# A change to a kernel

A Trainium2 kernel in raw Bass. Each change is traced through the code before it is run; then its result is given, and at the end why.

## The inputs

From the reference program:

~~~python
D_MODEL = 2048
BATCH = 1
SEQ = 256
DEPTH = 1
CHUNK = 64
Q_BLOCK = 128
MLA_HEADS = 16
QK_NOPE = 128
QK_ROPE = 64
V_HEAD = D_MODEL // MLA_HEADS
Q_LORA = 512
KV_LORA = 256
ROPE_THETA = 10000.0
CONV_CH = 1024
CONV_WIDTH = 31
MEM_LEN = 256
MEM_HEADS = 4
MEM_HEAD_DIM = D_MODEL // MEM_HEADS
D_FF = ((-(-8 * D_MODEL // 3)) + 255) // 256 * 256
N_IN = Q_LORA + KV_LORA + QK_ROPE + 2 * CONV_CH + 2 * D_MODEL
EPS = 1e-6
NEG_INF = -1e30
kernel_name = "hybrid_mla_conformer_gated_block"
_drawn_inputs = setup_inputs
def setup_inputs(seed: int = 0) -> dict:
    key = jax.random.key(seed)
    ks = jax.random.split(key, 32)
    f32 = jnp.float32
    L = DEPTH
    def w(k, shape, fan_in):
        return jax.random.normal(k, shape, f32) * (fan_in ** -0.5)
    def gain(k, shape):
        return 1.0 + 0.02 * jax.random.normal(k, shape, f32)
    def bias(k, shape):
        return 0.02 * jax.random.normal(k, shape, f32)
    x = jax.random.normal(ks[0], (BATCH, SEQ, D_MODEL), f32)
    mem = jax.random.normal(ks[1], (BATCH, MEM_LEN, D_MODEL), f32)
    offset = jax.random.randint(ks[2], (BATCH, 1), 0, 4096, dtype=jnp.int32)
    positions = (offset + jnp.arange(SEQ, dtype=jnp.int32)[None, :]).astype(jnp.int32)
    return {
        "x": x,
        "mem": mem,
        "positions": positions,
        "norm_mix": gain(ks[3], (L, D_MODEL)),
        "w_in": w(ks[4], (L, D_MODEL, N_IN), D_MODEL),
        "b_conv_in": bias(ks[5], (L, 2 * CONV_CH)),
        "norm_cq": gain(ks[6], (L, Q_LORA)),
        "w_uq": w(ks[7], (L, Q_LORA, MLA_HEADS * (QK_NOPE + QK_ROPE)), Q_LORA),
        "norm_ckv": gain(ks[8], (L, KV_LORA)),
        "w_ukv": w(ks[9], (L, KV_LORA, MLA_HEADS * (QK_NOPE + V_HEAD)), KV_LORA),
        "w_dw": w(ks[10], (L, CONV_WIDTH, CONV_CH), CONV_WIDTH),
        "b_dw": bias(ks[11], (L, CONV_CH)),
        "ln_conv_g": gain(ks[12], (L, CONV_CH)),
        "ln_conv_b": bias(ks[13], (L, CONV_CH)),
        "w_pw2": w(ks[14], (L, CONV_CH, D_MODEL), CONV_CH),
        "b_pw2": bias(ks[15], (L, D_MODEL)),
        "w_o": w(ks[16], (L, D_MODEL, D_MODEL), D_MODEL),
        "norm_cross": gain(ks[17], (L, D_MODEL)),
        "norm_mem": gain(ks[18], (L, D_MODEL)),
        "w_q_mem": w(ks[19], (L, D_MODEL, D_MODEL), D_MODEL),
        "w_kv_mem": w(ks[20], (L, D_MODEL, 2 * D_MODEL), D_MODEL),
        "w_o_mem": w(ks[21], (L, D_MODEL, D_MODEL), D_MODEL),
        "norm_ffn": gain(ks[22], (L, D_MODEL)),
        "w_gate": w(ks[23], (L, D_MODEL, D_FF), D_MODEL),
        "w_up": w(ks[24], (L, D_MODEL, D_FF), D_MODEL),
        "w_down": w(ks[25], (L, D_FF, D_MODEL), D_FF),
        "norm_final": gain(ks[26], (D_MODEL,)),
    }
def setup_inputs(seed=0):
    import zlib
    import numpy as np
    out = dict(_drawn_inputs(seed))
    spreads = {}
    factors = {'norm_mix': 6.791,
     'b_conv_in': 7.061,
     'norm_cq': 8.0,
     'norm_ckv': 8.0,
     'b_dw': 3.741,
     'ln_conv_g': 6.968,
     'ln_conv_b': 7.746,
     'b_pw2': 4.701,
     'norm_cross': 8.0,
     'norm_mem': 8.0,
     'norm_ffn': 4.021,
     'norm_final': 2.896}
    for name, (base, spread) in spreads.items():
        noise = np.random.default_rng([zlib.crc32(name.encode()), seed]).standard_normal(out[name].shape)
        drawn = base * np.exp(spread * noise) if base else spread * noise
        out[name] = __import__('jax').numpy.asarray(drawn.astype(out[name].dtype))
    for name, factor in factors.items():
        out[name] = (out[name] * factor).astype(out[name].dtype)
    return out
~~~

## The kernel

This version passes the check below. Parts that the changes do not touch are left out, as marked.

~~~python
import math
from contextlib import ExitStack
import numpy as np
import concourse.bass as bass
from concourse import mybir
F32 = mybir.dt.float32
F32R = mybir.dt.float32r
I32 = mybir.dt.int32
ACT = mybir.ActivationFunctionType
ALU = mybir.AluOpType
AX = mybir.AxisListType
ds = bass.ds
P = 128
TOK = 256
NB = TOK // P
D = 2048
DK = D // P
CH = 512
Q_LORA, KV_LORA, ROPE, NOPE, VH = 512, 256, 64, 128, 128
HEADS, PAIRS = 16, 8
CONV_CH, TAPS = 1024, 31
CT = CONV_CH // P
# ... lines 23 to 25 left out
EPS = 1e-6
# ... lines 27 to 31 left out
RING = 4
TW = 1024
# ... lines 34 to 37 left out
T_A, T_B, T_C = 0, 16, 48
T_E, T_D, T_F = 144, 208, 224
# ... lines 40 to 50 stand in the diff
ROW, _n = {}, 0
for _name, _rows in VECS:
# ... lines 53 to 71 stand in the diff
            return stack.enter_context(nc.sbuf_tensor(name, shape, dt))
# ... lines 73 to 79 stand in the diff
        mask = sb(ctx, "mask", [P, HALF])
        row_bc = sb(ctx, "row_bc", [P, D])
# ... lines 82 to 92 left out
        mean_sq = sb(ctx, "mean_sq", [P, 8, NB])
# ... lines 94 to 101 left out
        bn2 = sb(ctx, "bn2", [P, NB, 2])
        xs = sb(ctx, "xs", [P, NB, D])
# ... lines 104 to 109 stand in the diff
        cqT = [sb(early, f"cqT{j}", [P, 4, TOK], F32R) for j in range(2)]
        ckvT = [sb(early, f"ckvT{j}", [P, 2, TOK], F32R) for j in range(2)]
# ... lines 112 to 123 left out
        ln_tok = sb(early, "ln_tok", [P, NB, CONV_CH])
# ... lines 125 to 148 left out
        sc = ctx.enter_context(nc.psum_tensor("sc", [P, 2, CH], F32))
        ov = ctx.enter_context(nc.psum_tensor("ov", [P, CH], F32))
        xt = ctx.enter_context(nc.psum_tensor("xt", [P, CH], F32))
        raw_full = [sem(f"raw_full{s}") for s in range(RING)]
        hi_done = sem("hi_done")
        lo_done = sem("lo_done")
        tile_done = sem("tile_done")
# ... lines 156 to 158 left out
        turned = sem("turned")
        turned_hi = sem("turned_hi")
        turned_out = [sem(f"turned_out{s}") for s in range(2)]
        square_sum = sem("square_sum")
# ... lines 163 to 175 stand in the diff
        kr_ready = sem("kr_ready")
        kr_step = sem("kr_step")
# ... lines 178 to 203 left out
        def vcol(name, k):
            return vecT[:, ds(k + ROW[name], 1)] if not isinstance(k, int) else \
                vecT[:, ROW[name] + k:ROW[name] + k + 1]
# ... lines 207 to 212 stand in the diff
        @block.sync
        def _(sp):
            def tile(base, t, src, kt, n, ahead=0):
                s = t % RING
                if ahead >= 0 and not (isinstance(base, int) and base + t < RING):
                    sp.wait_ge(lo_done, base + (t + ahead - RING + 1))
# ... lines 219 to 235 stand in the diff
                for t in range(16):
# ... lines 237 to 271 left out
        def _(pe):
# ... lines 273 to 294 left out
            def turn_group(q, bank, blocks):
                if not (isinstance(q, int) and q == 0):
                    pe.wait_ge(turned_out[bank], q)
                for j, src in enumerate(blocks):
                    ins = turn(tp[:, bank, j * P:(j + 1) * P], src, ident[:, :])
                ins.then_inc(turned, 1)
# ... lines 301 to 308 left out
            def keep_busy(n):
                for _ in range(n):
                    mm(ov[:, 0:P], ident[:, :], ident[:, :], start=True, stop=True)
            def head_products():
                def passes(a, w, k, first, end):
                    for b in range(NB):
# ... lines 315 to 326 stand in the diff
                passes(0, w_lo, 0, False, False)
# ... lines 328 to 360 stand in the diff
                for b in range(NB):
                    if pos == 0:
                        pe.wait_ge(acc_free[b], 1)
                    for k in range(2):
                        n = COL_U - COL_KV
                        hi = mixT[0][:, 2 * pos + k, b * P:(b + 1) * P]
                        lo = mixT[1][:, 2 * pos + k, b * P:(b + 1) * P]
# ... lines 368 to 378 left out
            for c in range(4):
                for t in range(8):
# ... lines 381 to 384 left out
                    if t == 3 and c == 0:
                        pe.wait_ge(kr_ready, 1)
# ... lines 387 to 392 stand in the diff
                    turn_group(q, 0, [q_tok[:, b, h, 0:NOPE] for h in range(2) for b in range(NB)])
# ... lines 394 to 438 left out
            def gate_and_pair(i, first, last=False):
# ... lines 440 to 445 left out
                if first:
                    operand_ready(Q_CQ)
# ... lines 448 to 460 stand in the diff
                    pe.wait_ge(acc_free[b], chunk)
                    for k in range(2):
                        hi, lo = (ckvT[j][:, k, b * P:(b + 1) * P] for j in range(2))
# ... lines 464 to 471 left out
            def tile_products(base, t, pos, n_tiles, lhs, k0, kt, n, chunk):
# ... lines 473 to 487 left out
                ins.then_inc(tile_done, 1)
            gate_and_pair(0, True)
            with pe.Fori(1, PAIRS - 1) as i:
# ... lines 491 to 509 stand in the diff
                    products(c * 8 + T_E, t, 8, mixT, 2 * t, 2, CH, c + C_E)
# ... lines 511 to 654 left out
        def _(act):
# ... lines 656 to 667 left out
            def turned_hi_part(g, count, dst, gain=None, scale=1.0):
                act.wait_ge(turned, count)
                if gain is None:
                    fn(dst[0].rearrange("p k t -> p (k t)"), tp[:, g, :], ACT.Copy, scale=scale)\
                        .then_inc(turned_hi, 1)
                else:
                    for k in range(2):
                        ins = fn(dst[k], tp[:, g, k * TOK:(k + 1) * TOK], ACT.Copy, scale=gain[k])
                    ins.then_inc(turned_hi, 1)
            def sum_squares(n, norm, b, c, src, scale=None):
                if not (isinstance(n, int) and n == 0):
                    act.wait_ge(square_sum, n)
                kw = {} if scale is None else {"scale": scale}
                fn(junk[:, 0:src.shape[-1]], src, ACT.Square,
                   accum_out=sq[:, norm, b, cols(c, 1)], **kw).then_inc(square_sum, 1)
            tables = [0]
            def load_table(function):
                if tables[0]:
# ... lines 686 to 710 stand in the diff
                        acc_full(b, C_A, 8)
                        fn(stage[:, b, :], acc[:, b, :], ACT.Copy, scale=rfac[:, R_X, b:b + 1]).then_inc(stage_full, 1)
                        sum_squares(Z_CQ + b, R_CQ, b, 0, acc[:, b, :], rfac[:, R_X, b:b + 1])
                        act.wait_ge(square_sum, Z_CQ + b + 1)
# ... lines 715 to 733 stand in the diff
                if t == 7:
                    act.wait_ge(turned, 2 * Q_CQ + 2)
                    for b in range(NB):
                        acc_full(b, C_A + 1, 16)
                        fn(stage[:, b, 0:COL_U - COL_KV], acc[:, b, 0:COL_U - COL_KV], ACT.Copy,
                           scale=rfac[:, R_X, b:b + 1]).then_inc(stage_full, 1)
# ... lines 740 to 751 left out
            for c in range(4):
                for t in range(8):
# ... lines 754 to 765 left out
                    if c == 0 and t == 2:
                        turned_hi_part(0, 2 * Q_CKV + 1, [ckvT[0][:, k, :] for k in range(2)],
                                       gain=[vcol("norm_ckv", k) for k in range(2)])
                    if c == 0 and t == 4:
                        act.wait_ge(turned, 2 * Q_CKV + 2)
                        fn(krT[:, :], tp[:, 1, 0:TOK], ACT.Copy).then_inc(turned_out[1], 1)
                    if c == 2 and t == 2:
                        act.wait_ge(half_r_ready, 2)
                        sigmoid_turned(0, Q_B + 1)
# ... lines 775 to 782 stand in the diff
                    if not (isinstance(p, int) and p == 0):
                        act.wait_ge(scores_ready, 2 * p)
                    fn(qnT[:, :, :].rearrange("p h t -> p (h t)"), tp[:, 0, :], ACT.Copy).then_inc(turned_out[0], 1)
                    act.wait_ge(turned, 2 * q + 2)
                    fn(knT[:, :, :].rearrange("p h t -> p (h t)"), tp[:, 1, :], ACT.Copy).then_inc(turned_out[1], 1)
                if t == 1:
                    act.wait_ge(qr_turned, p + 1)
                    fn(qrT[:, :], xt[:, 0:TOK], ACT.Copy).then_inc(qr_out, 1)
                if t == 3:
                    act.wait_ge(max_ready, 2 * p + 2)
                    for h in range(2):
                        for b, (at, keys) in enumerate(((0, P), (P, TOK))):
                            fn(probs[:, h, at:at + keys], probs[:, h, at:at + keys], ACT.Exp,
                               bias=negmax[:, b, h:h + 1], accum_out=rowsum[:, b, h:h + 1]).then_inc(exp_done, 1)
                if t == 5:
                    act.wait_ge(probs_turned, p + 1)
                    if not (isinstance(p, int) and p == 0):
                        act.wait_ge(pv_done, p)
                    fn(probsT[:, :, :], sc[:, :, 0:HALF], ACT.Copy).then_inc(probs_out, 1)
            def gate_and_pair(i, first, last=False):
                for t in range(12):
# ... lines 804 to 818 left out
                    if t == 10:
                        if not first:
                            act.wait_ge(pv_done, i)
                        for b in range(NB):
                            acc_full(b, i * 3 + (C_C + 2), i * 12 + (T_C + 12))
                            fn(kv_tok[:, b, :, :].rearrange("p h d -> p (h d)"), acc[:, b, :], ACT.Copy,
                               scale=rfac[:, R_CKV, b:b + 1]).then_inc(kv_ready, 1)
# ... lines 826 to 829 left out
                    if first and t == 2:
                        act.wait_ge(g_ready, 1)
                        sigmoid_turned(1, Q_B + 3)
# ... lines 833 to 843 stand in the diff
                gate_and_pair(i, False)
            gate_and_pair(PAIRS - 1, False, last=True)
            def to_stage(chunk, last_tile, fills, before, norm):
                act.wait_ge(turned, before)
# ... lines 848 to 862 left out
            for t in range(8):
                if t == 7:
                    act.wait_ge(r_ready, R_MEM + 1)
                    to_stage(C_E, T_E + 8, 2 * S_K, 2 * (Q_B + 4), R_MEM)
                split_hi(T_E, t + 4)
# ... lines 868 to 881 stand in the diff
                for t in range(8):
# ... lines 883 to 1047 left out
        def _(dve):
# ... lines 1049 to 1059 left out
            def turned_lo_part(g, count, dst, gain=None, scale=1.0):
                dve.wait_ge(turned_hi, count)
                if gain is None:
                    V.scalar_tensor_tensor(out=dst[1][0].rearrange("p k t -> p (k t)"), in0=tp[:, g, :], scalar=scale,
                                           in1=dst[0][0].rearrange("p k t -> p (k t)").bitcast(F32),
                                           op0=ALU.mult, op1=ALU.subtract).then_inc(turned_out[g], 1)
                else:
                    for k in range(2):
                        ins = V.scalar_tensor_tensor(out=dst[1][k], in0=tp[:, g, k * TOK:(k + 1) * TOK],
                                                     scalar=gain[k], in1=dst[0][k].bitcast(F32),
                                                     op0=ALU.mult, op1=ALU.subtract)
                    ins.then_inc(turned_out[g], 1)
            sums = [0]
            def mean_square(norm, n, parts, count):
                dve.wait_ge(square_sum, count)
                if parts > 1:
                    V.tensor_reduce(ssum[:, norm, :], sq[:, norm, :, 0:parts], AX.X, ALU.add).then_inc(sums_step, 1)
                    sums[0] += 1
                    dve.wait_ge(sums_step, sums[0])
                    src = ssum[:, norm, :]
# ... lines 1080 to 1118 stand in the diff
                                       gain=[vcol("norm_cq", 2 * g + k) for k in range(2)])
            def glu_input(c, q):
                for g in range(2):
                    dve.wait_ge(turned, 2 * q + g + 1)
# ... lines 1123 to 1134 left out
            for c in range(4):
                for t in range(8):
# ... lines 1137 to 1139 left out
                    if c == 0 and t == 2:
                        turned_lo_part(0, H_CKV + 1, [[ckvT[j][:, k, :] for k in range(2)] for j in range(2)],
                                       gain=[vcol("norm_ckv", k) for k in range(2)])
                    if c == 1 and t == 2:
                        glu_input(0, Q_B)
                    if c == 2 and t == 3:
# ... lines 1146 to 1153 stand in the diff
                    a = conv[:, cols(j, 1), :].rearrange("p o t -> p (o t)")
                    wt = wdwT[:, cols(j, 1), w:w + 1].rearrange("p o t -> p (o t)")
                    if w == 0:
                        ins = V.tensor_scalar(a, u, wt, vcol("b_dw", j), ALU.mult, ALU.add)
# ... lines 1158 to 1161 left out
            def attention(t, p, q):
                if t == 2:
                    dve.wait_ge(scores_ready, 2 * p + 2)
                    if not (isinstance(p, int) and p == 0):
                        dve.wait_ge(probs_turned, p)
                    for h in range(2):
                        ins = V.scalar_tensor_tensor(out=probs[:, h, :], in0=sc[:, h, 0:HALF], scalar=MLA_SCALE,
                                                     in1=mask[:, :], op0=ALU.mult, op1=ALU.add)
                    ins.then_inc(scores_read, 1)
                    dve.wait_ge(scores_read, p + 1)
                    for b, (at, keys) in enumerate(((0, P), (P, TOK))):
                        V.tensor_reduce(negmax[:, b, :], probs[:, :, at:at + keys], AX.X, ALU.max, negate=True)\
                            .then_inc(max_ready, 1)
                if t == 3:
                    dve.wait_ge(exp_done, 4 * p + 4)
                    V.reciprocal(rowinv[:, :, :], rowsum[:, :, :]).then_inc(inv_ready, 1)
                if t == 7:
                    dve.wait_ge(pv_done, p + 1)
                    g = gates[:, :, cols(p * (2 * VH), 2 * VH)]
                    V.scalar_tensor_tensor(out=g, in0=g, scalar=1.0,
                                           in1=ov[:, :].rearrange("p (b n) -> p b n", b=NB),
                                           op0=ALU.add, op1=ALU.mult).then_inc(gated_step, 1)
                    dve.wait_ge(gated_step, p + 1)
                    dve.wait_ge(inv_ready, p + 1)
                    for b in range(NB):
                        gb = gates[:, b, cols(p * (2 * VH), 2 * VH)].rearrange("p (h d) -> p h d", h=2)
                        ins = V.tensor_tensor(gb, gb,
                                              rowinv[:, b, :, None].broadcast_to([P, 2, VH]), ALU.mult)
                    ins.then_inc(branch_a, 1)
# ... lines 1191 to 1193 left out
            def gate_and_pair(i, first, last=False):
# ... lines 1195 to 1200 stand in the diff
                        dve.wait_ge(wdw_ready, 1)
# ... lines 1202 to 1213 stand in the diff
            gate_and_pair(0, True)
            with dve.Fori(1, PAIRS - 1) as i:
# ... lines 1216 to 1219 left out
            def late_taps(c, t):
                order = [(half, EARLY_TAPS + w) for half in range(2) for w in range(LATE)]
                lo, hi = (min(len(order), n * 3) for n in (t, t + 1))
                for n in range(lo, hi):
                    half, w = order[n]
# ... lines 1225 to 1239 stand in the diff
            with dve.Fori(1, 4) as c:
# ... lines 1241 to 1472 left out
        def _(gp):
            G = nc.gpsimd
            G.memset(ident[:, :], 0.0).then_inc(ident_made, 1)
            gp.wait_ge(ident_made, 1)
# ... lines 1477 to 1482 stand in the diff
            steps = [0]
            def step(ins):
                steps[0] += 1
                ins.then_inc(trig_step, 1)
                gp.wait_ge(trig_step, steps[0])
# ... lines 1488 to 1507 left out
            for part in (c2, c3):
                step(G.tensor_scalar(trig[:, :, :, :], turns[:, :, :, :], part, None, ALU.mult))
                step(G.tensor_tensor(resid[:, :, :, :], resid[:, :, :, :], trig[:, :, :, :], ALU.subtract))
            step(G.tensor_scalar(resid[:, 1, :, :], resid[:, 1, :, :], math.pi / 2, None, ALU.add))
# ... lines 1512 to 1526 stand in the diff
                G.tensor_tensor(rfac[:, norm, :], mean_sq[:, norm, :], minus_half[:, :], ALU.pow).then_inc(r_ready, 1)
            def rope(src, dst, heads, wait, before, done):
# ... lines 1529 to 1535 left out
                G.tensor_tensor(b2, src[1], tab(1), ALU.mult).then_inc(wait, 1)
                gp.wait_ge(wait, before + 1)
                G.tensor_tensor(dst[0], a1, b1, ALU.subtract)
# ... lines 1539 to 1548 stand in the diff
            key = [stage[:, :, KV_LORA + 32 * k:KV_LORA + 32 * k + 32][:, :, None, :] for k in range(2)]
            rope(key, [qr_tok[:, :, 0:1, 32 * k:32 * k + 32] for k in range(2)], 1, kr_step, 0, None)\
                .then_inc(kr_step, 1)
            gp.wait_ge(kr_step, 2)
            G.tensor_copy(qr_tok[:, :, 1, :], qr_tok[:, :, 0, :]).then_inc(kr_ready, 1)
# ... lines 1554 to 1568 left out
            query_rope(0, True)
# ... lines 1570 to 1576 stand in the diff
            row_factor(R_LN)
            def keep_x(c, fills):
                at = gp.snap(c * CH) if not isinstance(c, int) else c * CH
                gp.wait_ge(stage_full, fills)
# ... lines 1581 to 1595 left out
            for c in range(3):
                gp.wait_ge(square_sum, Z_J + 2 * c + 2)
                at = slice(c * CH, (c + 1) * CH)
                G.tensor_tensor(xs[:, :, at], xs[:, :, at], row_bc[:, None, at].broadcast_to([P, NB, CH]),
                                ALU.mult).then_inc(gained, 1)
            for b in range(NB):
                gp.wait_ge(ms_ready, R_FIN + 1 + b)
                G.tensor_tensor(rfac[:, R_FIN, b:b + 1], mean_sq[:, R_FIN, b:b + 1], minus_half[:, b:b + 1], ALU.pow)\
# ... lines 1604 to 1621 stand in the diff
    program(nc, *args)
    r = _run(nc, [arrays], core_ids=[0])
    return r.results[0]["out_0_dram"]
~~~

## The check

Each version is built for the chip and then run in the instruction-level simulator with its race detector on. The run must end, and the outputs must be finite and agree with the reference within bounds. A version can fail by a data race, a semaphore race, a deadlock, NaN or inf, wrong values, a read of memory that it has not written, or a refusal by the build. The simulator fills memory that was never written with NaN and refuses most reads of bytes that still belong to an earlier tile.

## Change 1, to the kernel above

~~~diff
--- before.py
+++ after.py
@@ -40,11 +40,12 @@
 T_G, T_H, T_I, T_J = 256, 288, 320, 496
 T_END = 592
 C_A, C_B, C_C, C_E, C_D, C_F, C_G, C_H, C_I, C_J = 0, 2, 6, 30, 38, 42, 46, 50, 54, 76
-Q_X, Q_CQ, Q_CKV, Q_B, Q_C, Q_M0, Q_LAST, Q_M1 = 0, 4, 5, 6, 10, 17, 19, 20
-Q_K, Q_D, Q_F, Q_G, Q_H = 22, 26, 30, 31, 35
-H_X, H_CQ, H_CKV, H_M0, H_M1, H_D, H_F, H_H = 0, 8, 10, 11, 15, 19, 27, 29
+Q_CQ, Q_CKV, Q_B, Q_C, Q_LAST = 0, 1, 2, 6, 13
+Q_K, Q_D, Q_F, Q_G, Q_H = 14, 18, 22, 23, 27
+H_CQ, H_CKV, H_D, H_F, H_H = 0, 2, 3, 11, 13
 S_A, S_B, S_K, S_D, S_F, S_G, S_H, S_I = 0, 2, 6, 10, 14, 18, 22, 26
-Z_X, Z_CQ, Z_CKV, Z_MEM, Z_F, Z_H, Z_J = 0, 8, 10, 12, 20, 28, 36
+Z_CQ, Z_CKV, Z_F, Z_H, Z_J = 0, 2, 4, 12, 20
+G_X, G_MEM = 0, 8
 R_X, R_CQ, R_CKV, R_MEM, R_LN, R_CROSS, R_FFN, R_FIN = range(8)
 VECS = [("norm_mix", 16), ("norm_cross", 16), ("norm_mem", 16), ("norm_ffn", 16),
         ("b_conv_in", 16), ("norm_cq", 4), ("norm_ckv", 2), ("b_dw", 8), ("ln_conv_g", 8), ("ln_conv_b", 8)]
@@ -53,19 +54,14 @@
     ROW[_name] = _n
     _n += _rows
 NVEC = _n
-def program(nc, x, mem, positions, norm_mix, w_in, b_conv_in, norm_cq, w_uq, norm_ckv, w_ukv, w_dw,
-            b_dw, ln_conv_g, ln_conv_b, w_pw2, b_pw2, w_o, norm_cross, norm_mem, w_q_mem, w_kv_mem,
-            w_o_mem, norm_ffn, w_gate, w_up, w_down, norm_final, out):
+def program(nc, x, xT, memT, positions, vecs, w_in, w_uq, w_ukv, w_dwT, w_pw2, b_pw2, w_o, w_q_mem, w_kv_mem,
+            w_o_mem, w_gate, w_up, w_down, norm_final, out):
     def kview(w):
         return w.rearrange("o (k p) n -> (o p) k n", p=P)
     win_v, wuq_v, wukv_v, wpw_v, wo_v = map(kview, (w_in, w_uq, w_ukv, w_pw2, w_o))
     wq_v, wkv_v, wom_v, wg_v, wu_v, wd_v = map(kview, (w_q_mem, w_kv_mem, w_o_mem, w_gate, w_up, w_down))
     x_v = x.rearrange("o (b p) d -> (o p) b d", p=P)
-    mem_v = mem.rearrange("o (b p) d -> (o p) b d", p=P)
     out_v = out.rearrange("o (b p) d -> (o p) b d", p=P)
-    vec_dram = dict(norm_mix=norm_mix, norm_cross=norm_cross, norm_mem=norm_mem, norm_ffn=norm_ffn,
-                    b_conv_in=b_conv_in, norm_cq=norm_cq, norm_ckv=norm_ckv, b_dw=b_dw,
-                    ln_conv_g=ln_conv_g, ln_conv_b=ln_conv_b)
     ctx = ExitStack()
     with ctx:
         def sb(stack, name, shape, dt=F32):
@@ -73,7 +69,7 @@
         def sem(name):
             return ctx.enter_context(nc.semaphore(name))
         ident = sb(ctx, "ident", [P, P])
-        vec_rows = sb(ctx, "vec_rows", [P, P])
+        ones = sb(ctx, "ones", [P, 1])
         vecT = sb(ctx, "vecT", [P, NVEC])
         half_bg = sb(ctx, "half_bg", [P, CT])
         wdwT = sb(ctx, "wdwT", [P, CT, 32])
@@ -104,6 +100,10 @@
         raw = sb(ctx, "raw", [P, RING, TW])
         w_hi = sb(ctx, "w_hi", [P, RING, TW], F32R)
         w_lo = sb(ctx, "w_lo", [P, RING, TW], F32R)
+        xs_k = xs[:, :, :].rearrange("p b d -> p (b d)").rearrange("p (k t) -> p k t", t=TOK)
+        sq_age = ExitStack()
+        sqT = sb(sq_age, "sqT", [P, DK, TOK])
+        sq_age.close()
         early = ExitStack()
         gates = sb(early, "gates", [P, NB, 2 * D])
         mixT = [sb(early, f"mixT{j}", [P, DK, TOK], F32R) for j in range(2)]
@@ -163,13 +163,14 @@
         ms_ready = sem("ms_ready")
         r_ready = sem("r_ready")
         x_in = [sem(f"x_in{c}") for c in range(4)]
-        x_head, hi_head, lo_head = sem("x_head"), sem("hi_head"), sem("lo_head")
-        mem_in, x_back, mix_in, vec_in, wdw_in, pos_in, row_in, gain_in = (sem(n) for n in
-            ("mem_in", "x_back", "mix_in", "vec_in", "wdw_in", "pos_in", "row_in", "gain_in"))
+        x_head, raw_head, hi_head, lo_head = sem("x_head"), sem("raw_head"), sem("hi_head"), sem("lo_head")
+        mem_in, x_back, vec_in, wdw_in, pos_in, row_in, gain_in = (sem(n) for n in
+            ("mem_in", "x_back", "vec_in", "wdw_in", "pos_in", "row_in", "gain_in"))
+        op_hi, op_lo, sq_done, sq_added, sq_out = (sem(n) for n in
+            ("op_hi", "op_lo", "sq_done", "sq_added", "sq_out"))
         ident_made, consts_made, freq_made, zeros_made = (sem(n) for n in
             ("ident_made", "consts_made", "freq_made", "zeros_made"))
-        vec_turned, vec_ready, wdw_turned, wdw_ready = (sem(n) for n in
-            ("vec_turned", "vec_ready", "wdw_turned", "wdw_ready"))
+        wdw_ready = sem("wdw_ready")
         trig_step, angles_ready, trig_ready = sem("trig_step"), sem("angles_ready"), sem("trig_ready")
         sums_step = sem("sums_step")
         half_r_ready = sem("half_r_ready")
@@ -207,6 +208,7 @@
         def cols(start, n):
             return slice(start, start + n) if isinstance(start, int) else ds(start, n)
         flat = "p f b j -> p (f b j)"
+        wdw_raw = ln_tok[:, 0, 0:CT * TAPS].rearrange("p (j w) -> p j w", w=TAPS)
         def down_tile(t):
             return (2 * t, 2) if t < 16 else (16 + t, 1) if t < 20 else (2 * t - 4, 2)
         block = ctx.enter_context(nc.Block())
@@ -219,17 +221,20 @@
                 dst = raw[:, s, 0:kt * n].rearrange("p (k n) -> p k n", k=kt)
                 sp.dma_start(dst, src).then_inc(raw_full[s], 16)
             def x_piece(lo, hi, done):
-                sp.dma_start(xs[:, :, lo:hi], x_v[:, :, lo:hi]).then_inc(done, 16)
-            x_piece(0, TOK, x_head)
+                sp.dma_start(xs_k[:, lo:hi, :], xT[:, lo:hi, :]).then_inc(done, 16)
+            sp.dma_start(raw[:, 0, 0:CH], win_v[:, 0, 0:CH]).then_inc(raw_head, 16)
+            x_piece(0, 2, x_head)
             for t in range(16):
                 if t in (2, 4, 6):
-                    x_piece(t * TOK, (t + 2) * TOK, x_in[t // 2])
-                if t < 8:
+                    x_piece(2 * t, 2 * t + 4, x_in[t // 2])
+                if t == 0:
+                    sp.dma_start(raw[:, 0, CH:TW], win_v[:, 1, 0:CH]).then_inc(raw_full[0], 16)
+                elif t < 8:
                     tile(T_A, t, win_v[:, 2 * t:2 * t + 2, 0:CH], 2, CH)
                 else:
                     tile(T_A, t, win_v[:, 2 * t - 16:2 * t - 14, COL_KV:COL_U], 2, COL_U - COL_KV)
                 if t == 0:
-                    x_piece(TOK, CH, x_in[0])
+                    x_piece(2, 4, x_in[0])
             with sp.Fori(0, 2) as i:
                 col_a = sp.snap(i * CH + COL_U)
                 col_g = sp.snap(i * CH + (COL_U + CONV_CH))
@@ -315,12 +320,12 @@
                         ins = mm(acc[:, b, :], mixT[a][:, k, b * P:(b + 1) * P], w[:, 0, k * CH:(k + 1) * CH],
                                  start=first, stop=end)
                     return ins
-                pe.wait_ge(turned_hi, 1)
+                pe.wait_ge(op_hi, 1)
                 pe.wait_ge(hi_head, 1)
                 passes(0, w_hi, 0, True, False)
                 pe.wait_ge(hi_done, 1)
                 passes(0, w_hi, 1, False, False)
-                pe.wait_ge(turned_out[0], 1)
+                pe.wait_ge(op_lo, 1)
                 passes(1, w_hi, 0, False, False)
                 passes(1, w_hi, 1, False, False)
                 pe.wait_ge(lo_head, 1)
@@ -328,33 +333,22 @@
                 pe.wait_ge(lo_done, 1)
                 passes(0, w_lo, 1, False, False).then_inc(tile_done, 1)
             pe.wait_ge(ident_made, 2)
-            keep_busy(5)
-            pe.wait_ge(mix_in, 16)
-            turn(xt[:, 0:DK], vec_rows[0:DK, :], ident[0:DK, 0:DK]).then_inc(vec_turned, 1)
-            def turn_x(g, q):
-                turn_group(q, g % 2, [xs[:, b, (2 * g + k) * P:(2 * g + k + 1) * P]
-                                      for k in range(2) for b in range(NB)])
-            pe.wait_ge(x_head, 16)
-            turn_x(0, 0)
-            keep_busy(5)
-            pe.wait_ge(x_in[0], 16)
-            turn_x(1, 0)
+            keep_busy(17)
+            def add_squares(n):
+                pe.wait_ge(sq_added, n + 1)
+                for b in range(NB):
+                    for k in range(4):
+                        ins = mm(xt[:, b:b + 1], sqT[:, k, b * P:(b + 1) * P], ones[:, :], start=k == 0, stop=k == 3)
+                ins.then_inc(sq_out, 1)
+            pe.wait_ge(consts_made, 2)
             for t in range(8):
                 if t == 0:
                     head_products()
                 else:
-                    pe.wait_ge(turned_out[t % 2], t // 2 + 1)
+                    pe.wait_ge(op_lo, t + 1)
                     products(T_A, t, 8, mixT, 2 * t, 2, CH, C_A)
-                if t + 2 < 8:
-                    if t % 2 == 0:
-                        pe.wait_ge(x_in[t // 2 + 1], 16)
-                    turn_x(t + 2, t // 2 + 1)
-            pe.wait_ge(vec_in, 16 * (len(VECS) - 1))
-            turn(xt[:, P:P + NVEC], vec_rows[0:NVEC, :], ident[0:NVEC, 0:NVEC]).then_inc(vec_turned, 1)
-            pe.wait_ge(wdw_in, 16)
-            for j in range(CT):
-                ins = turn(sc[:, 0, 32 * j:32 * j + TAPS], ln_tok[0:TAPS, 0, j * P:(j + 1) * P], ident[0:TAPS, 0:TAPS])
-            ins.then_inc(wdw_turned, 1)
+                if t == 6:
+                    add_squares(0)
             for t in range(8, 16):
                 pos = t - 8
                 pe.wait_ge(lo_done, t + 1)
@@ -387,6 +381,8 @@
                         turn_group(Q_CKV, 1, [qr_tok[:, b, :, :].rearrange("p h d -> p (h d)") for b in range(NB)])
                     if t == 1 and c > 0:
                         turn_stage(Q_B + c - 1, 2 * (S_B + c))
+                    if t == 7 and c == 3:
+                        add_squares(1)
             def attention(t, p, q):
                 if t == 0:
                     pe.wait_ge(q_ready, 2 * p + 2)
@@ -448,13 +444,7 @@
                     pe.wait_ge(turned_out[0], Q_CKV + 1)
                 for t in range(2):
                     tile_products(i * 12 + T_C, 8 + t, t, 2, cqT, 2 * t, 2, UQ, i * 3 + (C_C + 1))
-                    if last and t == 0:
-                        turn_x(0, Q_M0)
-                        turn_x(1, Q_M0)
                 kv_products(i * 12 + T_C, i * 3 + (C_C + 2))
-                if last:
-                    turn_x(2, Q_M0 + 1)
-                    turn_x(3, Q_M0 + 1)
             def kv_products(base, chunk):
                 pe.wait_ge(lo_done, base + 12)
                 for b in range(NB):
@@ -491,19 +481,12 @@
                 gate_and_pair(i, False)
             gate_and_pair(PAIRS - 1, False, last=True)
             for t in range(8):
-                pe.wait_ge(turned_out[t % 2], (Q_M0 + t // 2 if t < 4 else Q_M1 + t // 2 - 2) + 1)
+                pe.wait_ge(op_lo, G_MEM + t + 1)
                 products(T_E, t, 8, mixT, 2 * t, 2, CH, C_E)
                 if t == 1:
                     attention(0, PAIRS - 1, Q_LAST)
                     attention(1, PAIRS - 1, Q_LAST)
-                if t == 2:
-                    turn_x(4, Q_M1)
-                    turn_x(5, Q_M1)
-                    attention(2, PAIRS - 1, Q_LAST)
-                if t == 4:
-                    turn_x(6, Q_M1 + 1)
-                    turn_x(7, Q_M1 + 1)
-                if t == 5 or t == 7:
+                if t == 2 or t == 5 or t == 7:
                     attention(t, PAIRS - 1, Q_LAST)
             with pe.Fori(1, 4) as c:
                 for t in range(8):
@@ -686,25 +669,33 @@
                     act.wait_ge(table_loaded, tables[0])
                 tables[0] += 1
                 fn(table_out[:, :], minus_half[:, 0:1], function).then_inc(table_loaded, 1)
-            act.dma_start(vec_rows[0:DK, :], norm_mix.rearrange("o (r p) -> (o r) p", p=P)).then_inc(mix_in, 16)
+            act.dma_start(vecT[:, :], vecs).then_inc(vec_in, 16)
             act.dma_start(pos_i[:, :], positions.rearrange("o (b p) -> p (o b)", p=P),
                           allow_slow_non_contiguous=True).then_inc(pos_in, 16)
             act.wait_ge(consts_made, 1)
             load_table(ACT.Square)
-            act.wait_ge(vec_ready, 1)
-            def x_hi(g, name, count):
-                turned_hi_part(g % 2, count, [mixT[0][:, 2 * g + k, :] for k in range(2)],
-                               gain=[vcol(name, 2 * g + k) for k in range(2)])
-            x_hi(0, "norm_mix", 1)
+            act.wait_ge(vec_in, 16)
+            def operand_hi(g, name):
+                for k in range(2 * g, 2 * g + 2):
+                    ins = fn(mixT[0][:, k, :], xs_k[:, k, :], ACT.Copy, scale=vcol(name, k))
+                ins.then_inc(op_hi, 1)
+            def squares(g):
+                fn(sqT[:, 2 * g:2 * g + 2, :], xs_k[:, 2 * g:2 * g + 2, :], ACT.Square).then_inc(sq_done, 1)
+            act.wait_ge(x_head, 16)
+            operand_hi(0, "norm_mix")
+            act.wait_ge(raw_head, 16)
+            fn(w_hi[:, 0, 0:CH], raw[:, 0, 0:CH], ACT.Copy).then_inc(hi_head, 1)
             act.wait_ge(raw_full[0], 16)
-            fn(w_hi[:, 0, 0:CH], raw[:, 0, 0:CH], ACT.Copy).then_inc(hi_head, 1)
             fn(w_hi[:, 0, CH:TW], raw[:, 0, CH:TW], ACT.Copy).then_inc(hi_done, 1)
-            x_hi(1, "norm_mix", 2)
+            act.wait_ge(x_in[0], 16)
+            operand_hi(1, "norm_mix")
             split_hi(T_A, 1)
             split_hi(T_A, 2)
             for t in range(8):
                 if t < 6:
-                    x_hi(t + 2, "norm_mix", t + 3)
+                    if t % 2 == 0:
+                        act.wait_ge(x_in[t // 2 + 1], 16)
+                    operand_hi(t + 2, "norm_mix")
                 if t == 7:
                     act.wait_ge(r_ready, R_X + 1)
                     for b in range(NB):
@@ -715,19 +706,14 @@
                         act.sem_inc(acc_free[b], 1)
                 for ahead in range(t + 3 if t < 5 else t + 4, t + 4 if t < 4 else t + 5):
                     split_hi(T_A, ahead, TW if ahead < 8 else 2 * (COL_U - COL_KV))
-                if t < 4:
-                    act.wait_ge(x_in[t], 16)
-                    if t == 0:
-                        act.wait_ge(x_head, 16)
-                    for b in range(NB):
-                        sum_squares(Z_X + 2 * t + b, R_X, b, t, xs[:, b, t * CH:(t + 1) * CH])
+                for g in ((0, 1), (2, 3), (4,), (5,), (6, 7), (), (), ())[t]:
+                    squares(g)
             for t in range(8):
                 if t == 1:
                     act.wait_ge(angles_ready, 1)
                     fn(trig[:, :, :, :].rearrange(flat), resid[:, :, :, :].rearrange(flat), ACT.Sin)\
                         .then_inc(trig_ready, 1)
                 if t == 2:
-                    act.wait_ge(vec_ready, 2)
                     for g in range(2):
                         turned_hi_part(g, 2 * Q_CQ + g + 1, [cqT[0][:, 2 * g + k, :] for k in range(2)],
                                        gain=[vcol("norm_cq", 2 * g + k) for k in range(2)])
@@ -775,8 +761,9 @@
                     if c == 3 and t < 4:
                         if t == 0:
                             act.wait_ge(mem_in, 64)
-                        for b in range(NB):
-                            sum_squares(Z_MEM + 2 * t + b, R_MEM, b, t, xs[:, b, t * CH:(t + 1) * CH])
+                            act.wait_ge(sq_out, 1)
+                        for g in (2 * t, 2 * t + 1):
+                            squares(g)
             def attention(t, p, q):
                 if t == 0:
                     act.wait_ge(turned, 2 * q + 1)
@@ -833,11 +820,9 @@
                     if not first:
                         attention(t, i - 1, i + (Q_C - 1))
                     if last and t == 8:
-                        x_hi(0, "norm_mem", 2 * Q_M0 + 1)
-                        x_hi(1, "norm_mem", 2 * Q_M0 + 2)
-                    if last and t == 11:
-                        x_hi(2, "norm_mem", 2 * Q_M0 + 3)
-                        x_hi(3, "norm_mem", 2 * Q_M0 + 4)
+                        act.wait_ge(tile_done, i * 12 + (T_C + 8))
+                    if last and t >= 8:
+                        operand_hi(t - 8, "norm_mem")
             act.wait_ge(r_ready, R_CKV + 1)
             gate_and_pair(0, True)
             with act.Fori(1, PAIRS - 1) as i:
@@ -868,14 +853,10 @@
                 if t == 1:
                     attention(0, PAIRS - 1, Q_LAST)
                     attention(1, PAIRS - 1, Q_LAST)
-                if t == 2:
-                    x_hi(4, "norm_mem", 2 * Q_M1 + 1)
-                    x_hi(5, "norm_mem", 2 * Q_M1 + 2)
+                if t < 4:
+                    operand_hi(t + 4, "norm_mem")
                 if t == 3:
                     attention(3, PAIRS - 1, Q_LAST)
-                if t == 4:
-                    x_hi(6, "norm_mem", 2 * Q_M1 + 3)
-                    x_hi(7, "norm_mem", 2 * Q_M1 + 4)
                 if t == 5:
                     attention(5, PAIRS - 1, Q_LAST)
             with act.Fori(1, 4) as c:
@@ -1080,39 +1061,53 @@
                 else:
                     src = sq[:, norm, :, 0:1].rearrange("p b o -> p (b o)")
                 V.tensor_scalar(mean_sq[:, norm, :], src, 1.0 / n, EPS, ALU.mult, ALU.add).then_inc(ms_ready, 1)
-            dve.wait_ge(vec_turned, 1)
-            V.tensor_copy(vecT[:, 0:DK], xt[:, 0:DK]).then_inc(vec_ready, 1)
-            dve.wait_ge(vec_ready, 1)
-            def x_lo(g, name, count):
-                turned_lo_part(g % 2, count, [[mixT[j][:, 2 * g + k, :] for k in range(2)] for j in range(2)],
-                               gain=[vcol(name, 2 * g + k) for k in range(2)])
-            x_lo(0, "norm_mix", 1)
+            dve.wait_ge(vec_in, 16)
+            def operand_lo(g, name, count):
+                dve.wait_ge(op_hi, count)
+                for k in range(2 * g, 2 * g + 2):
+                    ins = V.scalar_tensor_tensor(out=mixT[1][:, k, :], in0=xs_k[:, k, :], scalar=vcol(name, k),
+                                                 in1=mixT[0][:, k, :].bitcast(F32), op0=ALU.mult, op1=ALU.subtract)
+                ins.then_inc(op_lo, 1)
+            def fold_squares(n, part):
+                if part == 0:
+                    dve.wait_ge(sq_done, 8 * n + 4)
+                    V.tensor_tensor(sqT[:, 0:4, :], sqT[:, 0:4, :], sqT[:, 4:8, :], ALU.add).then_inc(sums_step, 1)
+                else:
+                    dve.wait_ge(sq_done, 8 * n + 8)
+                    V.tensor_tensor(sqT[:, 8:12, :], sqT[:, 8:12, :], sqT[:, 12:16, :], ALU.add).then_inc(sums_step, 1)
+                sums[0] += 1
+                if part == 1:
+                    dve.wait_ge(sums_step, sums[0])
+                    V.tensor_tensor(sqT[:, 0:4, :], sqT[:, 0:4, :], sqT[:, 8:12, :], ALU.add).then_inc(sq_added, 1)
+            def mean_of_folded(n, norm):
+                dve.wait_ge(sq_out, n + 1)
+                V.tensor_scalar(mean_sq[:, norm, :], xt[:, 0:NB], 1.0 / D, EPS, ALU.mult, ALU.add).then_inc(ms_ready, 1)
+            operand_lo(0, "norm_mix", 1)
             for done, ready, half in ((hi_head, lo_head, slice(0, CH)), (hi_done, lo_done, slice(CH, TW))):
                 dve.wait_ge(done, 1)
                 V.tensor_tensor(w_lo[:, 0, half], raw[:, 0, half], w_hi[:, 0, half].bitcast(F32),
                                 ALU.subtract).then_inc(ready, 1)
-            x_lo(1, "norm_mix", 2)
+            operand_lo(1, "norm_mix", 2)
             split_lo(T_A, 1)
             split_lo(T_A, 2)
             for t in range(16):
                 if t < 6:
-                    x_lo(t + 2, "norm_mix", t + 3)
+                    operand_lo(t + 2, "norm_mix", t + 3)
                 for ahead in range(t + 3 if t < 5 else t + 4, t + 4 if t < 4 else t + 5):
                     split_lo(T_A, ahead, TW if ahead < 8 or ahead >= 16 else 2 * (COL_U - COL_KV))
-                if t == 4:
-                    mean_square(R_X, D, 4, Z_X + 8)
+                if t == 2 or t == 5:
+                    fold_squares(0, t // 4)
+                if t == 6:
+                    mean_of_folded(0, R_X)
+                if t == 8:
                     dve.wait_ge(r_ready, R_X + 1)
                     V.tensor_scalar(half_rx[:, :], rfac[:, R_X, :], 0.5, None, ALU.mult).then_inc(half_r_ready, 1)
                 if t == 8:
                     mean_square(R_CQ, Q_LORA, 1, Z_CQ + 2)
-                    dve.wait_ge(vec_turned, 2)
-                    V.tensor_copy(vecT[:, DK:], xt[:, P + DK:P + NVEC]).then_inc(vec_ready, 1)
-                    dve.wait_ge(vec_ready, 2)
                     V.tensor_scalar(half_bg[:, :], vecT[:, ROW["b_conv_in"] + CT:ROW["b_conv_in"] + 2 * CT], 0.5,
                                     None, ALU.mult).then_inc(half_r_ready, 1)
-                    dve.wait_ge(wdw_turned, 1)
-                    V.tensor_scalar(wdwT[:, :, 0:TAPS], sc[:, 0, 0:32 * CT].rearrange("p (j w) -> p j w", w=32)[:, :, 0:TAPS],
-                                    0.5, None, ALU.mult).then_inc(wdw_ready, 1)
+                    dve.wait_ge(wdw_in, 16)
+                    V.tensor_scalar(wdwT[:, :, 0:TAPS], wdw_raw, 0.5, None, ALU.mult).then_inc(wdw_ready, 1)
                 if t == 10:
                     for g in range(2):
                         turned_lo_part(g, H_CQ + g + 1, [[cqT[j][:, 2 * g + k, :] for k in range(2)] for j in range(2)],
@@ -1146,8 +1141,8 @@
                         glu(0, Q_B + 1)
                     if c == 3 and t == 2:
                         glu_input(1, Q_B + 2)
-                    if c == 3 and t == 5:
-                        mean_square(R_MEM, D, 4, Z_MEM + 8)
+                    if c == 3 and t in (3, 5):
+                        fold_squares(1, t // 4)
             def taps(j, w0, w1, before):
                 for w in range(w0, w1):
                     u = uT[:, cols(j, 1), w:w + TOK].rearrange("p o t -> p (o t)")
@@ -1195,6 +1190,8 @@
                 for t in range(12):
                     width = {8: 2 * UQ, 9: 2 * UQ, 10: CH, 11: CH}.get(t + 4, TW)
                     split_lo(i * 12 + T_C, t + 4, width)
+                    if first and t == 1:
+                        mean_of_folded(1, R_MEM)
                     if first and t == 3:
                         glu(1, Q_B + 3)
                         dve.wait_ge(g_ready, 2)
@@ -1202,12 +1199,8 @@
                         dve.wait_ge(zeros_made, 1)
                     if not first:
                         attention(t, i - 1, i + (Q_C - 1))
-                    if last and t == 8:
-                        x_lo(0, "norm_mem", H_M0 + 1)
-                        x_lo(1, "norm_mem", H_M0 + 2)
-                    if last and t == 11:
-                        x_lo(2, "norm_mem", H_M0 + 3)
-                        x_lo(3, "norm_mem", H_M0 + 4)
+                    if last and t >= 8:
+                        operand_lo(t - 8, "norm_mem", G_MEM + t - 7)
                     at = share_first if first else share_last if last else share
                     if at[t + 1] > at[t]:
                         taps(i, at[t], at[t + 1], i * EARLY_TAPS + at[t])
@@ -1225,15 +1218,12 @@
                     taps(c * 2 + half, w, w + 1, c * (2 * LATE) + (after_c + n))
             for t in range(8):
                 split_lo(T_E, t + 4)
+                if t < 4:
+                    operand_lo(t + 4, "norm_mem", G_MEM + t + 5)
                 if t == 2:
-                    x_lo(4, "norm_mem", H_M1 + 1)
-                    x_lo(5, "norm_mem", H_M1 + 2)
                     attention(2, PAIRS - 1, Q_LAST)
                 if t == 3:
                     attention(3, PAIRS - 1, Q_LAST)
-                if t == 4:
-                    x_lo(6, "norm_mem", H_M1 + 3)
-                    x_lo(7, "norm_mem", H_M1 + 4)
                 if t == 7:
                     attention(7, PAIRS - 1, Q_LAST)
                 late_taps(0, t)
@@ -1477,6 +1467,7 @@
             G.affine_select(out=ident[:, :], in_=ident[:, :], compare_op=ALU.not_equal, fill=1.0, base=0,
                             pattern=[[-1, P]], channel_multiplier=1).then_inc(ident_made, 1)
             G.memset(minus_half[:, :], -0.5).then_inc(consts_made, 1)
+            G.memset(ones[:, :], 1.0).then_inc(consts_made, 1)
             for j in range(ROPE // 2):
                 ins = G.memset(inv_freq[:, j:j + 1], INV_FREQ[j])
             ins.then_inc(freq_made, 1)
@@ -1512,15 +1503,12 @@
             lim = 3.1415925
             G.tensor_scalar(resid[:, :, :, :], resid[:, :, :, :], lim, -lim, ALU.min, ALU.max).then_inc(angles_ready, 1)
             gp.wait_ge(tile_done, 1)
-            for name, rows in VECS[1:]:
-                gp.dma_start(vec_rows[ROW[name]:ROW[name] + rows, :],
-                             vec_dram[name].rearrange("o (r p) -> (o r) p", p=P)).then_inc(vec_in, 16)
-            gp.dma_start(ln_tok[0:TAPS, 0, :], w_dw[0, :, :]).then_inc(wdw_in, 16)
+            gp.dma_start(wdw_raw, w_dwT[:, :, :]).then_inc(wdw_in, 16)
             G.memset(mask[:, :], 0.0).then_inc(consts_made, 1)
-            gp.wait_ge(consts_made, 2)
+            gp.wait_ge(consts_made, 3)
             G.memset(mask[0:64, 64:P], NEG).then_inc(consts_made, 1)
             G.memset(mask[0:64, P + 192:P + TOK], NEG).then_inc(consts_made, 1)
-            gp.wait_ge(consts_made, 4)
+            gp.wait_ge(consts_made, 5)
             G.memset(uT[:, :, 0:TAPS - 1], 0.0).then_inc(zeros_made, 1)
             def row_factor(norm):
                 gp.wait_ge(ms_ready, norm + 1)
@@ -1539,10 +1527,10 @@
                 return G.tensor_tensor(dst[1], a2, b2, ALU.add)
             row_factor(R_X)
             row_factor(R_CQ)
-            gp.wait_ge(turned, 8)
-            gp.wait_ge(square_sum, Z_X + 8)
+            gp.wait_ge(op_lo, G_MEM)
+            gp.wait_ge(sq_done, 8)
             def load_memory(c):
-                gp.dma_start(xs[:, :, c * CH:(c + 1) * CH], mem_v[:, :, c * CH:(c + 1) * CH]).then_inc(mem_in, 16)
+                gp.dma_start(xs_k[:, 4 * c:4 * c + 4, :], memT[:, 4 * c:4 * c + 4, :]).then_inc(mem_in, 16)
             load_memory(0)
             gp.wait_ge(stage_full, 4)
             gp.wait_ge(trig_ready, 1)
@@ -1570,7 +1558,7 @@
             with gp.Fori(1, PAIRS) as i:
                 gp.wait_ge(rope_ready, i)
                 query_rope(i, False)
-            gp.wait_ge(turned, 2 * (Q_M1 + 2))
+            gp.wait_ge(op_lo, G_MEM + 8)
             for c in range(4):
                 gp.wait_ge(tile_done, T_E + 8 * c + 8)
                 gp.dma_start(xs[:, :, c * CH:(c + 1) * CH], x_v[:, :, c * CH:(c + 1) * CH]).then_inc(x_back, 16)
@@ -1604,18 +1592,24 @@
                     .then_inc(r_ready, 1)
 INV_FREQ = [float(f) for f in
             np.float32(1) / np.float32(10000) ** (np.arange(0, ROPE, 2, dtype=np.float32) / np.float32(ROPE))]
-_INS = ["x", "mem", "positions", "norm_mix", "w_in", "b_conv_in", "norm_cq", "w_uq", "norm_ckv", "w_ukv",
-        "w_dw", "b_dw", "ln_conv_g", "ln_conv_b", "w_pw2", "b_pw2", "w_o", "norm_cross", "norm_mem",
-        "w_q_mem", "w_kv_mem", "w_o_mem", "norm_ffn", "w_gate", "w_up", "w_down", "norm_final"]
+_INS = ["x", "xT", "memT", "positions", "vecs", "w_in", "w_uq", "w_ukv", "w_dwT", "w_pw2", "b_pw2", "w_o",
+        "w_q_mem", "w_kv_mem", "w_o_mem", "w_gate", "w_up", "w_down", "norm_final"]
+def _feature_major(a):
+    return a.reshape(TOK, DK, P).transpose(2, 1, 0)
 def kernel(**inputs):
     import numpy as _np
     import concourse.bacc as _bacc
     from concourse import mybir as _mybir
     from concourse.bass_utils import run_bass_kernel_spmd as _run
     nc = _bacc.Bacc("TRN2", target_bir_lowering=False, num_devices=1)
+    laid = dict(inputs)
+    laid["xT"] = _feature_major(inputs["x"])
+    laid["memT"] = _feature_major(inputs["mem"])
+    laid["vecs"] = _np.concatenate([inputs[name].reshape(-1, P) for name, _ in VECS]).transpose(1, 0)
+    laid["w_dwT"] = inputs["w_dw"].reshape(TAPS, CT, P).transpose(2, 1, 0)
     arrays, args = {}, []
     for name in _INS:
-        a = _np.ascontiguousarray(inputs[name])
+        a = _np.ascontiguousarray(laid[name])
         arrays[f"in_{name}_dram"] = a
         args.append(nc.dram_tensor(f"in_{name}_dram", a.shape, _mybir.dt.from_np(a.dtype), kind="ExternalInput").ap())
     args.append(nc.dram_tensor("out_0_dram", (1, TOK, D), F32, kind="ExternalOutput").ap())
~~~

### Trace

1. Inventory, in diff order.
   - Constants: the Q, H and Z families are renumbered, and G_X, G_MEM = 0, 8 are new.
   - Arguments: xT, memT, vecs and w_dwT replace mem, w_dw and the separate vectors.
   - SBUF: vec_rows goes and ones [P,1] comes. xs_k is a view of xs. sqT [P,16,256] is opened and closed before `early`, so it overlays gates.
   - Semaphores: raw_head, op_hi, op_lo, sq_done, sq_added and sq_out are added; mix_in, vec_turned, vec_ready and wdw_turned go. wdw_raw views ln_tok.
   - SP: slot 0 of raw is loaded in halves; x pieces are indexed by k.
   - PE: the x and mem transposes go; add_squares writes xt[:,0:2].
   - ACT: operand_hi and squares. DVE: operand_lo, fold_squares, mean_of_folded, a direct wdwT scale.
   - Pool: ones memset, consts_made counts, w_dwT and memT loads, new waits. Host: relayouts.

2. Host shapes. x reshaped (256,16,128) and transposed (2,1,0) gives (128,16,256), feature k*128+p at [p,k,:], which matches xs_k. vecs stacks 16*5+4+2+8*3 = 110 rows and transposes to (128,110) = vecT. w_dw becomes (31,8,128), then (128,8,31), and wdw_raw is 248 floats seen as (8,31). All agree.

3. Q numbering. Old groups X took 0..3. New CQ 0, CKV 1, B 2..5, and C starts at 6. Pairs i=1..7 use i+5 = 6..12, Q_LAST 13, Q_K 14, D 18, F 22, G 23, H 27. The old gaps 4,4,1,4 are kept. For q=0, `turn_group` skips its wait, and no earlier tp writer remains. The turned_out counts therefore stay dense.

4. H and Z. H: CQ 0..1, CKV 2, D 3..10, F 11, H 13; old gaps 8 and 2 are kept. Z: CQ 0, CKV 2, F 4, H 12, J 20; old 20, 28, 36 all drop by 16, equal to the removed 8+8. `sum_squares` at n=0 skips the wait and is the first user of junk.

5. Input arrival. x_head covers k 0..1, x_in[0] k 2..3, and x_in[1..3] cover 4..7, 8..11, 12..15. ACT at t=0 waits x_in[1] before operand 2 (k 4,5). t=2 waits x_in[2] before k 8,9, and t=4 waits x_in[3] before k 12,13. Squares: t=0 g 0,1; t=1 g 2,3 (k 4..7); t=2 g 4; t=3 g 5; t=4 g 6,7. Each lies in loaded data, and the eight increments are sq_done 1..8. DVE reads xs_k only after op_hi, which carries the order.

6. Slot 0. raw_head guards columns 0:512 and raw_full[0]=16 guards 512:1024. Both are waited before the ACT copies. DVE waits hi_head and hi_done. Tile 4 reuses slot 0 after lo_done 1, which DVE gives after its first half too. raw_full[0] remains a multiple of 16 per use.

7. First fold. DVE t=2 waits sq_done 4 (ACT t=1). t=5 takes 5//4 = 1 and waits 8 (ACT t=4). Part 1 waits sums_step for both halves before the last add, so the same-engine read-after-write is closed. Columns 0..3 then hold all 16. Does PE starve? At t=6 it waits sq_added 1 after issuing tile 6. DVE t=5 needs split 9, whose slot needs tile 5, already issued. There is no cycle.

8. add_squares. lhsT is sqT[:,k,128 tokens], rhs is ones [128,1], and the output is xt[:,b]. The start of b=1 clears bank bits only after b=0 has its four products, and the data stays, as the Trainium skill's PSUM page says. DVE reads xt[:,0:2] after sq_out, so each read does not meet the products before it in the bank.

9. R_X chain. DVE t=6 gives ms_ready 1, Pool gives r_ready 1, and ACT t=7 proceeds and frees acc. PE tile 8 needs acc_free 1. DVE reaches t=6 needing split 10, hence tile 6, already done before add_squares. DVE's r_ready wait is now at t=8. This ends without a loop.

10. Could sqT collide with gates? sqT is 16,384 bytes, covering gates[:,0,:]. The second use is ACT c=3 t 0..3, after sq_out 1. Gate values for pair 0 come from acc after tile T_C+8, and PE issues add_squares(1) at c=3 t=7, before those tiles. MATMULs complete in order, so the gate write follows the read. DVE's folds precede sq_added. Whether some scratch view at 192 to 203 also uses gates is left out.

11. Second round counts. c=3 t=3 waits 12 (ACT through t=1); t=5 waits 16. PE waits sq_added 2. DVE reads xt in pair 0 at t=1. The next printed user of xt, read by ACT as qrT, is pair 0's attention, run in `gate_and_pair(1)`; PE reaches it only after lo_done values given later by DVE, so no overwrite or bank conflict.

12. Does the later R_MEM mean block Pool? ms_ready 4 arrives in pair 0 at t=1. The placement of row_factor(R_MEM) is left out. DVE up to that point needs splits T_C+4 and T_C+5, which ask SP, PE and ACT, and ACT reaches them behind its wait for r_ready R_CKV + 1 from Pool. A cycle would need a Pool product behind `row_factor(R_MEM)` that is not visible here.

13. Memory load over xs. Pool waits op_lo 8 and sq_done 8, which cover every reader in round one. ACT waits mem_in 64 for all four pieces. The return load waits op_lo 16, after all hi, lo and square reads.

14. mixT overwrite. ACT in the last pair at t=8 waits tile_done 7*12+56 = 140, tile 139 being the last gate product. Its hi part was split at t=3, and ACT's attention parts t≤7 are behind it, so PE can get there. DVE waits op_hi t+1 = 9..12, then t+13 = 13..16 in the T_E loop. PE waits op_lo 9..16. Each count matches its producer.

15. consts_made. minus_half 1, ones 2, mask 3, then 4 and 5; the Pool waits are 3 and 5. DVE's mask reads follow zeros_made, which follows the wait for 5. ACT's wait for 1 is met by minus_half, the first of these on the queue.

16. Vectors and taps. ACT and DVE both wait vec_in 16 before vecT. DVE waits wdw_in 16 before reading wdw_raw. half_r_ready still gets two increments. Space: vec_rows frees 512 bytes, ones adds little, and sqT lies inside a larger tensor.

17. Weighing. No printed place fails. The riskiest new access is sqT over gates, closed by PE order: add_squares(1) comes before the gate products that the gate write waits for. The remaining risk is unseen views of gates or ln_tok and the unseen place of row_factor(R_MEM). The forecast is a pass.

Verdict before the run: it passes the check (chance of passing: 84 in 100).

### Result

The version passed the check. It also gave the right result on a Trainium2 chip.

## Why change 1 passed

A near version failed with a data race:

~~~text
RaceCondition: Single-core race (core 0)
READ(xs) without proper synchronization with prior op WRITE(xs) that updates x_in3 to 16, but this READ only waited on x_in3 >= 0. The prior op is SDMA packets on HWDGE queue of SP (qSPDynamicHW) engines 0,1,2,3,4,5,6,7,8,9,10,11,12,13,14,15 (#11 on engine 0).
Prior Instruction I-65 :  SP DMACopy out=[dt.float32@xs_set+3072:[[4096, 128], [1, 1024]]] in=[dt.float32@in_xT_dram_set+3072:[[4096, 128], [1, 1024]]] queue=qSPDynamicHW mode=Copy oob_is_err=True cce_op=AluOpType.bypass single_packet=False ant_dge_precooked=True  update:S[x_in3]+=16
[cut]
~~~

From that version to this one:

~~~diff
--- before.py
+++ after.py
@@ -348,5 +348,5 @@
                     pe.wait_ge(op_lo, t + 1)
                     products(T_A, t, 8, mixT, 2 * t, 2, CH, C_A)
-                if t == 5:
+                if t == 6:
                     add_squares(0)
             for t in range(8, 16):
@@ -707,7 +707,6 @@
                 for ahead in range(t + 3 if t < 5 else t + 4, t + 4 if t < 4 else t + 5):
                     split_hi(T_A, ahead, TW if ahead < 8 else 2 * (COL_U - COL_KV))
-                if t < 4:
-                    for g in ((0, 1, 2), (3, 4), (5, 6), (7,))[t]:
-                        squares(g)
+                for g in ((0, 1), (2, 3), (4,), (5,), (6, 7), (), (), ())[t]:
+                    squares(g)
             for t in range(8):
                 if t == 1:
@@ -1097,5 +1096,5 @@
                 for ahead in range(t + 3 if t < 5 else t + 4, t + 4 if t < 4 else t + 5):
                     split_lo(T_A, ahead, TW if ahead < 8 or ahead >= 16 else 2 * (COL_U - COL_KV))
-                if t == 2 or t == 4:
+                if t == 2 or t == 5:
                     fold_squares(0, t // 4)
                 if t == 6:
~~~

The easiest place to break is the first round of squares, where ACT reads pieces of `xs_k` that five separate DMAs fill. Code rule: `x_in[3]` covers k 12 to 15, since `x_piece(2 * t, 2 * t + 4, x_in[t // 2])` runs with t = 6. ACT waits for it only at t = 4, through `act.wait_ge(x_in[t // 2 + 1], 16)`. The passing schedule `((0, 1), (2, 3), (4,), (5,), (6, 7), (), (), ())[t]` puts groups 6 and 7, which read exactly k 12 to 15, at t = 4, behind that wait.

The near version ran `(5, 6)` at t = 2 and `(7,)` at t = 3. The message names the write at `xs_set+3072`, and 3072 / 256 = 12, so k 12 to 15, with a read that waited on `x_in3 >= 0`. The reading instruction is cut; it is likely group 6 at t = 2. The near version also had group 4 (k 8, 9) at t = 1, ahead of the `x_in[2]` wait at t = 2. The message does not name that pair. Likely `raw_full[0]` of tile 4, issued after that piece, ordered it: the Trainium skill's DMA page says a semaphore write lands after every earlier write of its SDMA engine. The body of `split_hi` is left out.

The trace in hindsight. The forecast was right. Step 5 decided it: it placed the three `x_in` waits at t = 0, 2 and 4 and the groups "t=4 g 6,7" behind the last, which is exactly the order the near version lacked. Step 10 left open unseen views of gates, and step 12 the unseen place of `row_factor(R_MEM)`. The pass and the right result on the chip settle both for this version. Step 17 ranked sqT over gates as the riskiest access, while the near run broke at the arrival of x, which step 5 had closed.

To carry over. When work that reads a tensor loaded in pieces is moved between loop trips, list for each trip the indices it reads and check that the engine is ordered after the DMA covering them, for example by its own earlier wait, or by a wait on a later increment of an engine that waited for that DMA, as DVE here through op_hi.
